# A change to a kernel

A Trainium2 kernel in raw Bass. Each change is traced through the code before it is run; then its result is given, and at the end why.

## The inputs

From the reference program:

~~~python
D_MODEL = 1024
BATCH = 1
SEQ = 256
DEPTH = 2
CTX_LEN = 256
GRID_W = 64
HEAD_DIM = 64
MIX_W = D_MODEL
A_HEADS = D_MODEL // (4 * HEAD_DIM)
A_DK = HEAD_DIM // 2
A_DV = HEAD_DIM
A_W = A_HEADS * HEAD_DIM
B_HEADS = 3 * D_MODEL // (8 * HEAD_DIM)
B_KV_HEADS = 2
B_W = B_HEADS * HEAD_DIM
B_KV_W = B_KV_HEADS * HEAD_DIM
C_HEADS = 3 * D_MODEL // (8 * HEAD_DIM)
C_W = C_HEADS * HEAD_DIM
WIN_H = 8
WIN_W = 16
Q_BLOCK = 128
ROPE_THETA = 10000.0
EPS = 1e-6
SPLIT_SIZES = (A_W, A_W, A_W, A_W, B_W, B_KV_W, B_KV_W, B_W, C_W, C_W, C_W, C_W)
IN_W = sum(SPLIT_SIZES)
N_MIXERS = 2
RMS_EPS = 1e-6
LN_EPS = 1e-5
GMLP_EXPAND = 2
GMLP_WIDTH = GMLP_EXPAND * D_MODEL
GMLP_CHUNK = 128
GMLP_GROUPS = 8
GMLP_GROUP_WIDTH = GMLP_WIDTH // GMLP_GROUPS
HEADS_PER_GROUP = D_MODEL // HEAD_DIM
DILATED_GROUPS = ((128, 1), (512, 4), (2048, 16))
N_DIL_GROUPS = len(DILATED_GROUPS)
ATTN_WIDTH = HEADS_PER_GROUP * HEAD_DIM
ATTN_BLOCK = 128
N_A_LAYERS = (DEPTH + 1) // 2
def setup_inputs(seed=0):
    out = dict(first_inputs(seed))
    for name, value in second_inputs(seed + 1).items():
        if name != "x":
            out[name + "_2"] = value
    return out
def setup_inputs(seed=0):
    import zlib
    import numpy as np
    out = dict(_drawn_inputs(seed))
    spreads = {}
    factors = {'norm_g': 4.282,
     'b_ada': 4.317,
     'diff_q_norm': 8.0,
     'diff_k_norm': 8.0,
     'lambda_q1': 5.256,
     'lambda_k1': 7.892,
     'lambda_q2': 8.0,
     'lambda_k2': 8.0,
     'diff_subln': 6.096,
     'gqa_q_norm': 8.0,
     'gqa_k_norm': 8.0,
     'nat_q_norm': 8.0,
     'nat_k_norm': 8.0,
     'nat_rpb': 8.0,
     'a_ln_b_2': 30.265,
     'norm_post_2': 4.885,
     'a_ln_g_2': 8.0,
     'a_b_s_2': 4.253}
    for name, (base, spread) in spreads.items():
        noise = np.random.default_rng([zlib.crc32(name.encode()), seed]).standard_normal(out[name].shape)
        drawn = base * np.exp(spread * noise) if base else spread * noise
        out[name] = jnp.asarray(drawn.astype(out[name].dtype))
    for name, factor in factors.items():
        out[name] = (out[name] * factor).astype(out[name].dtype)
    return out
~~~

## The kernel

This version passes the check below. Parts that the changes do not touch are left out, as marked.

~~~python
import math
from contextlib import ExitStack
import numpy as np
import concourse.bass as bass
from concourse import mybir
F32 = mybir.dt.float32
F32R = mybir.dt.float32r
ALU = mybir.AluOpType
ACT = mybir.ActivationFunctionType
AX = mybir.AxisListType.X
P = 128
D = 1024
SEQ = 256
KT = D // P
NC = 512
HD = 64
A_HEADS, B_HEADS, B_KV, C_HEADS = 4, 6, 2, 6
EPS = 1e-6
LN_EPS = 1e-5
NEG = -1e30
GRID_W, WIN_H, WIN_W = 64, 8, 16
# ... lines 22 to 33 left out
X_TILES, CTX_TILES = (0, 1), (2, 3)
# ... lines 35 to 40 left out
DIN_COLS = [2 * i for i in range(9)] + [18, 19] + [2 * i + 1 for i in range(9)]
GIN_COLS = [4, 5, 6, 7, 0, 1, 2, 3, 8, 9, 10, 11]
# ... lines 43 to 52 left out
    tt = FIRST_TURNED.get((c, n, k))
# ... lines 54 to 57 left out
    return ALL_TILES if ph in ("in0", "out0", "in1") else X_TILES
# ... lines 59 to 64 left out
RAW = 3
# ... lines 66 to 76 left out
PIECES = (first_pieces() + ada_pieces(1, (4, 5)) + pieces_of("out0") + pieces_of("in1")
# ... lines 78 to 131 left out
    if ph in FIRST_SCORES:
# ... lines 133 to 144 left out
    for i, tt in enumerate(tts):
# ... lines 146 to 161 left out
    def at(self, key):
        assert key not in self.found, (self.name, key)
        self.value += self.step
        self.found[key] = self.value
        return self.sem, self.step
    def seen(self, key):
        if self.known is None:
            return self.sem, self.step
        return self.sem, self.known[self.name][key]
def first_then_second_block(nc, a, out, known):
    counts = {}
    with ExitStack() as ctx:
# ... lines 174 to 221 left out
        y_out = region(14336, (2, D))
# ... lines 223 to 225 left out
        post_gain = x[:, 2, :]
# ... lines 227 to 244 left out
        SS, RS, NM, Z, RZ, NM1 = 0, 8, 12, 16, 224, 24
        DIFF_SS, DIFF_RS, LN_MV, LN_RS, POST_SS, POST_SUM, POST_RS = 32, 48, 64, 68, 70, 74, 76
# ... lines 247 to 250 left out
        def sm(col, n=1):
            return small[:, col:col + n]
# ... lines 253 to 260 left out
        start_loads = {n: sem(f"loaded_{n}", 16) for n in (
            "rows", "x", "ctx", "tab", "mask", "gains", "lambdas", "rpb", "gate_bias", "bias", "ln", "ws",
            "post", "dil_tab", "dil_mask")}
# ... lines 264 to 272 left out
        squares, rstd, normed = sem("squares"), sem("rstd"), sem("normed")
        tpose, scaled_v, scaled_a = sem("tpose"), sem("scaled_v"), sem("scaled_a")
        h_hi_made, h_lo_made = sem("h_hi_made"), sem("h_lo_made")
        projected = sem("projected")
# ... lines 277 to 279 left out
        values_kept = sem("values_kept")
        tabs_made = sem("tabs_made")
        out_scaled, added = sem("out_scaled"), sem("added")
# ... lines 283 to 288 left out
        post_sum, post_v = sem("post_sum"), sem("post_v")
        dil_rope, dil_heads_made = sem("dil_rope"), sem("dil_heads_made")
        def made_heads(u):
            if u[0] == "din":
                return dil_heads_made.seen(u)
            return (heads_made if roped(*u[1:]) else head_scaled).seen(u)
        def ada_whos(name, j):
            return (0,) if name == "ada1" and j >= 4 else (0, 1)
        def ada_used(p):
            return ada_vector.seen((*p, 1, ada_whos(*p[:2])[-1]))
# ... lines 299 to 305 stand in the diff
        def bank_of(*use):
            return banks[bank_for[use]]
        def freed(use):
            kind, rest = use[0], use[1:]
            if kind == "proj":
                return freed_by(*rest)
            if kind == "norm":
                _, ph, tt, half = use
                if ph == "in0":
                    return first_scaled(tt, half)
                return (scaled_v if half == 0 else scaled_a).seen((ph, tt))
            if kind == "y":
                return h_lo_made.seen(rest)
            if kind == "heads":
                return heads_turned.seen(rest)
            if kind == "spatial":
                return gated.seen(rest)
            if kind == "ws":
                return setup_a.seen("ws_turned" + str(rest[0]))
            if kind == "rows":
                return setup_v.seen("cols")
            if kind == "ada":
                return ada_kept.seen(rest)
            if kind == "ada_row":
                return ada_row_made.seen(rest[0])
            if kind == "score":
                return exps.seen(rest)
            if kind == "pT":
                return pT_a.seen(rest[0])
            if kind == "out":
                return y_made.seen(rest[0])
            if kind == "dscore":
                return row_max.seen(("dil", rest[0]))
            if kind == "dpT":
                return pT_a.seen(("dil", *rest))
            assert kind == "dout"
            return y_made.seen(("dil", rest[0]))
        def first_scaled(tt, half):
            return (scaled_a if tt % 2 else scaled_v).seen(("in0", tt, half))
        def freed_by(ph, c, tt):
            u = (ph, c, tt)
            if ph in ("out0", "out1"):
# ... lines 348 to 355 stand in the diff
            if pair == PROJ[ph][1] // 2 - 1:
                return projected.seen((ph, c, tiles_of(ph)[-1]))
            return piece_used.seen(p)
        def place_of(ph, kt):
            return (kt + 8) % 16 if ph == "gout" else kt + 8 if ph == "dout" else kt
        def k_tile(ph, c, kt):
            return (kt + 8) % 16 if ph == "gout" and c == 1 else kt
# ... lines 363 to 370 left out
        def head_span(ph, c, tt):
            if ph in ("in0", "in1") and c in CHUNK_HEADS:
                parts = [kept_columns(ph, c, tt, s[0], s[1]) for s in CHUNK_HEADS[c]]
                parts = [q for q in parts if q]
                return parts[0][0], sum(q[1] for q in parts)
            if ph == "din" and DIN_COLS[c] < 18 and (DIN_COLS[c] // 2) % 3 < 2:
                return 0, NC
# ... lines 378 to 394 left out
        def rope_product(eng, to, source, off, pitch, w, d, table):
            h = d // 2
            turned = bass.AP(source, off + h, [[pitch, P], [d, w // d], [-h, 2], [1, h]])
            return eng.tensor_tensor(to.rearrange("p (n a h) -> p n a h", a=2, h=h), turned,
                                     table.rearrange("p (a h) -> p a h", a=2).unsqueeze(1).broadcast_to([P, w // d, 2, h]),
                                     ALU.mult)
# ... lines 401 to 433 left out
        def weight_source(p):
            ph, c, pair = p
            if ph.startswith("ada"):
                src, col = a["w_ada"][int(ph[3])], c * NC
            elif ph in ("in0", "in1"):
                src, col = a["w_in"][int(ph[2])], c * NC
            elif ph in ("out0", "out1"):
                src, col = a["w_out"][int(ph[3])], c * NC
            elif ph == "gin":
                src, col = a["a_w_in_2"][0], GIN_COLS[c] * NC
            elif ph == "gout":
                src, col = a["a_w_out_2"][0], c * NC
                pair = k_tile(ph, c, 2 * pair) // 2
            elif ph == "din":
                src, col = a["b_w_in_2"][0], DIN_COLS[c] * NC
            else:
                src, col = a["b_w_out_2"][0], c * NC
            return src[pair * 2 * P:(pair + 1) * 2 * P, col:col + NC].rearrange("(k p) n -> p k n", p=P)
        @block.sync
        def _(sp):
# ... lines 454 to 465 left out
            for n, p in enumerate(PIECES):
                if n >= RAW:
                    was = PIECES[n - RAW]
                    if was[0].startswith("ada"):
                        sp.wait_ge(*ada_used(was))
                    else:
                        sp.wait_ge(*weights_hi.seen(was))
                        sp.wait_ge(*weights_lo.seen(was))
# ... lines 474 to 477 left out
                if n == 8:
                    sp.wait_ge(*projected.seen(("in0", 0, 3)))
# ... lines 480 to 489 left out
            for tt in X_TILES:
                for c in range(2):
                    sp.wait_ge(*added.seen(("dout", c, tt)))
                    sp.dma_start(o[tt][:, c * NC:(c + 1) * NC], x[:, tt, c * NC:(c + 1) * NC]).then_inc(*stored.at((tt, c)))
            sp.wait_ge(*stored.seen((1, 1)))
        @block.tensor
        def _(pe):
# ... lines 497 to 569 left out
            def product(ph, c, p, k, tt):
# ... lines 571 to 587 left out
                if last:
                    mm.then_inc(*projected.at((ph, c, tt)))
# ... lines 590 to 604 left out
            def project(ph, between=None, after_piece=None, chunk0=0):
# ... lines 606 to 670 left out
            def attention1(layer):
# ... lines 672 to 707 left out
                def attend(i):
                    u = units[i]
                    _, qt, kind, h = u
                    if h == 0 and qt == 0:
                        c = {"A": 1, "B": 3, "C": 6}[kind]
                        for tt in ALL_TILES:
                            pe.wait_ge(*values_kept.seen((ph, c, tt)))
# ... lines 715 to 743 left out
            def attention2():
# ... lines 745 to 777 left out
                def attend(i):
                    qt, h = units[i]
                    if h in (0, DIL_HEADS // 2) and qt == 0:
                        for c in ([8, 5, 2] if h == 0 else [19, 16, 13]):
                            for tt in X_TILES:
                                pe.wait_ge(*values_kept.seen(("din", c, tt)))
                    for part in range(qt + 1):
                        pe.wait_ge(*freed(("dpT", i, part)))
# ... lines 786 to 892 left out
        def _(act):
# ... lines 894 to 903 left out
            def square(ph, tt, half):
                act.activation(junk, x[:, tt, half * NC:(half + 1) * NC], ACT.Square, accum_out=sm(SS + 2 * tt + half)) \
                    .then_inc(*squares.at((ph, tt, half)))
                act.wait_ge(*squares.seen((ph, tt, half)))
            def norm_tile(ph, tt):
# ... lines 909 to 923 left out
                for half in range(2):
                    if half == 1:
                        act.wait_ge(*scaled_a.seen((ph, tt)))
                    act.activation(hT4(h_hi, ph, half * 4, tt), v[:, half * 512:(half + 1) * 512].rearrange("p (k t) -> p k t", k=4),
                                   ACT.Copy).then_inc(*h_hi_made.at((ph, tt, half)))
# ... lines 929 to 944 left out
            def y_part(ph, tt, q):
                act.wait_ge(*tpose.seen((ph, tt, q)))
                act.activation(hT4(h_hi, ph, q * 4, tt), bank_of("y", ph, tt, q)[:, :].rearrange("p (k t) -> p k t", k=4),
                               ACT.Copy).then_inc(*h_hi_made.at((ph, tt, q)))
            def process_in(ph, c, beside, turned):
                for tt in tiles_of(ph):
# ... lines 951 to 955 left out
                    act.wait_ge(*projected.seen(u))
# ... lines 957 to 976 left out
                    last.then_inc(*values_kept.at(u))
# ... lines 978 to 980 left out
            def square_heads(ph, c, k):
# ... lines 982 to 985 left out
                if span:
# ... lines 987 to 989 left out
                    act.wait_ge(*values_kept.seen(u))
                    a_, b_ = span[0], span[0] + span[1]
                    act.activation(sq[:, a_:b_], heads[u[2]][:, a_:b_], ACT.Square).then_inc(*head_sq.at(u))
            def turned_heads(ph, c, tt):
# ... lines 994 to 1017 left out
                act.activation(dst[:, tile0 + t0:tile0 + t0 + n, tt * P:(tt + 1) * P],
                               bank_of("heads", ph, c, tt)[:, t0 * P:(t0 + n) * P].rearrange("p (k t) -> p k t", k=n),
                               ACT.Copy).then_inc(*heads_turned.at((ph, c, tt)))
            def project(ph, process, after_piece=None, turns=None):
                pairs = PROJ[ph][1] // 2
                tts = tiles_of(ph)
                limit = SPLIT_AT[(ph, 0, 0)] + PROJ[ph][0] * pairs if ph == "in0" else len(SPLITS)
                for c in range(PROJ[ph][0] - (1 if FOLLOWING.get(ph) and pairs <= SPLIT else 0)):
                    for n in range(pairs):
                        p = (ph, c, n)
                        if ph in FOLLOWING and c == PROJ[ph][0] - 1 and n >= pairs - SPLIT:
                            continue
                        at = [turned_at(ph, c, n, k) for k in range(2)]
                        if at[0] and at[0][1] in tts:
                            turned_heads(ph, *at[0])
                        if after_piece:
                            after_piece((p, 0))
                        if ph in ("in0", "in1"):
                            square_heads(ph, c - 1, n + 2)
                        if turns:
                            turns(p)
                        if n < pairs - 1:
                            split_until(min(limit, SPLIT_AT[p] + SPLIT + 1))
                        if n < pairs - 1 and at[1] and at[1][1] in tts:
                            turned_heads(ph, *at[1])
                        if n < pairs - 1 or not after_piece:
                            if n == pairs - 1:
                                split_until(min(limit, SPLIT_AT[p] + SPLIT + (1 if ph in FOLLOWING else 0)))
                                process(ph, c)
                                split_until(min(limit, SPLIT_AT[p] + SPLIT + 1))
                        else:
                            process(ph, c, lambda: after_piece((p, 1)),
                                    lambda: turned_heads(ph, *at[1]) if at[1] and at[1][1] in tts else None)
                            split_until(min(limit, SPLIT_AT[p] + SPLIT + 1))
                            continue
                        if after_piece:
                            after_piece((p, 1))
            def attention1(layer):
# ... lines 1056 to 1079 left out
                def keep_turned(i):
# ... lines 1081 to 1085 left out
                    act.activation(pT[i % 2][:, k0:512], bank_of("pT", u)[:, k0:512], ACT.Copy).then_inc(*pT_a.at(u))
# ... lines 1087 to 1126 left out
            def first_h_hi(tt, half):
                act.wait_ge(*first_scaled(tt, half))
                act.activation(hT4(h_hi, "in0", half * 4, tt), first_vt[half][tt % 2].rearrange("p (k t) -> p k t", k=4),
                               ACT.Copy).then_inc(*h_hi_made.at(("in0", tt, half)))
            def first_scale(tt, half):
# ... lines 1132 to 1136 left out
                for i in range(4):
                    kt = 4 * half + i
                    ins = act.activation(first_vt[half][1][:, i * P:(i + 1) * P], bank_of("norm", "in0", tt, half)[:, i * P:(i + 1) * P],
# ... lines 1140 to 1154 left out
            for layer in range(2):
# ... lines 1156 to 1158 left out
                project(ph, lambda ph, c: None)
                for tt in tiles_of(following):
                    act.wait_ge(*added.seen((ph, 0, tt)))
                    square(following, tt, 0)
                def last_squares(tt):
                    if tt in tiles_of(following):
                        act.wait_ge(*added.seen((ph, 1, tt)))
# ... lines 1166 to 1169 left out
            def process_gin(ph, c):
                if c == 1:
                    for half in range(2):
                        act.wait_ge(*tpose.seen(("ws", half)))
                        act.activation(ws_T[:, half * 4:half * 4 + 4, :], bank_of("ws", half)[:, :].rearrange("p (g t) -> p g t", g=4),
                                       ACT.Copy).then_inc(*setup_a.at("ws_turned" + str(half)))
                for tt in X_TILES:
                    u = (ph, c, tt)
                    act.wait_ge(*projected.seen(u))
                    bank = bank_of("proj", *u)
                    if c < 4:
                        act.activation(gv[:, tt, c * NC:(c + 1) * NC], bank[:, :], ACT.Gelu).then_inc(*values_kept.at(u))
                    elif c < 8:
                        act.activation(gu[:, tt, (c - 4) * NC:(c - 3) * NC], bank[:, :], ACT.Gelu).then_inc(*values_kept.at(u))
                    else:
# ... lines 1185 to 1187 left out
                        act.activation(silu_z[j % 4], bank[:, :], ACT.Silu).then_inc(*values_kept.at(u))
            def gated_turns(p):
                if p in GATED_TURNS:
                    for tt in X_TILES:
                        y_part("gout", tt, GATED_TURNS[p])
            project("gin", process_gin, None, gated_turns)
            def post_tile(ph, c, tt):
# ... lines 1195 to 1202 stand in the diff
                act.activation(junk, bank[:, :], ACT.Square, accum_out=sm(POST_SS + 2 * tt + c)) \
                    .then_inc(*values_kept.at(u))
            def process_post(ph, c):
                for tt in X_TILES:
                    post_tile(ph, c, tt)
            def squares_after_post(tt):
                for half in range(2):
                    act.wait_ge(*added.seen(("gout", half, tt)))
                    square("din", tt, half)
            project("gout", process_post, None, gated_turns)
            end_of("gout", lambda tt: post_tile("gout", 1, tt), squares_after_post)
            def process_din(ph, c, beside, turned):
                col = DIN_COLS[c]
                for tt in X_TILES:
# ... lines 1217 to 1221 left out
                    act.wait_ge(*projected.seen(u))
                    src = bank_of("proj", *u)[:, :]
                    if col >= 18:
                        act.activation(dgate[:, tt, (col - 18) * NC:(col - 17) * NC], src, ACT.Silu).then_inc(*values_kept.at(u))
                    else:
                        act.activation(dvals[:, tt, col // 6, (col % 2) * NC:(col % 2 + 1) * NC], src, ACT.Copy) \
                            .then_inc(*values_kept.at(u))
# ... lines 1229 to 1233 left out
            def dil_keep(i):
                qt = dil_unit(i)[0]
                for part in range(qt + 1):
# ... lines 1237 to 1240 left out
                    act.activation(pT2[i % 2][:, lo:lo + n], bank_of("dpT", i, part)[:, 0:n], ACT.Copy).then_inc(*pT_a.at(("dil", i, part)))
            def dil_step(i):
# ... lines 1243 to 1248 left out
                if i in HALF_TURNED:
                    y_part("dout", HALF_TURNED[i], 0)
            project_with("din", process_din, (dil_step, len(steps_beside("din")), 32))
            for tt in X_TILES:
                y_part("dout", tt, 1)
            project("dout", process_post)
            process_post("dout", 1)
        @block.gpsimd
        def _(pool):
# ... lines 1258 to 1261 left out
                               pattern=[[-1, P]], channel_multiplier=1).then_inc(*setup_p.at("ident"))
            pool.memset(sm(POWER), -0.5).then_inc(*setup_p.at("power"))
            half = sm(POWER)
            def power(out_ap, in_ap, n, scale, eps, done, key):
                pool.tensor_scalar(out_ap, in_ap, scale, eps, ALU.mult, ALU.add).then_inc(*means.at((done.name, key)))
                pool.wait_ge(*means.seen((done.name, key)))
# ... lines 1268 to 1277 stand in the diff
            pool.dma_start(win_mask[:, :], a["window"]).then_inc(*start_loads["mask"].at(0))
            for layer in range(2):
                for name, col, n in (("diff_q_norm", 0, 32), ("diff_k_norm", 32, 32), ("gqa_q_norm", 64, 64),
                                     ("gqa_k_norm", 128, 64), ("nat_q_norm", 192, 64), ("nat_k_norm", 256, 64),
                                     ("diff_subln", SUBLN_AT, 64)):
                    pool.dma_start(gains[:, layer, col:col + n], a[name][layer:layer + 1, :].broadcast_to([P, n])) \
# ... lines 1284 to 1288 left out
            def bias_rows(k):
# ... lines 1290 to 1294 left out
                else:
                    pool.wait_ge(*projected.seen(BIAS_ROWS_AFTER[k]))
# ... lines 1297 to 1304 left out
            def load_bias(layer):
                for i in range(2):
                    pool.wait_ge(*bias_out[i].seen(GRID_W // SKEW_ROWS - 2 + i))
                for b in range(2):
                    for h in range(C_HEADS):
                        line = (layer * C_HEADS + h) * RPB_LINES + 1 - b
                        src = a["bias"][line:line + 6, :, WIN_W:WIN_W + GRID_W].rearrange("m q k -> q m k")
                        pool.dma_start(nat_bias[b * GRID_W:(b + 1) * GRID_W, h, :, :], src) \
                            .then_inc(*start_loads["bias"].at((layer, b, h)))
            def mask_bias(layer):
                pool.wait_ge(*start_loads["bias"].seen((layer, 1, C_HEADS - 1)))
                pool.wait_ge(*start_loads["mask"].seen(0))
                for h in range(C_HEADS):
                    ins = pool.tensor_tensor(nat_bias[:, h, :, :], nat_bias[:, h, :, :],
                                             win_mask[:, :].unsqueeze(1).broadcast_to([P, 6, GRID_W]), ALU.add)
                ins.then_inc(*bias_masked.at(layer))
            def make_tabs(layer):
                pool.wait_ge(*start_loads["tab"].seen(0))
                pool.wait_ge(*setup_v.seen("q_gains"))
                for tt in range(2):
                    for q in range(2):
                        for at, d, g in ((0, 32, 0), (32, 64, 64)):
# ... lines 1327 to 1330 left out
                            pool.tensor_tensor(o1.rearrange("p (a h) -> p a h", a=2), g.rearrange("p (a h) -> p a h", a=2),
                                               cos.unsqueeze(1).broadcast_to([P, 2, h]), ALU.mult)
                            pool.tensor_tensor(o2[:, 0:h], minus_sin, g[:, h:d], ALU.mult)
                            ins = pool.tensor_tensor(o2[:, h:d], sin, g[:, 0:h], ALU.mult)
                ins.then_inc(*tabs_made.at(layer))
            def process_in(ph, c, stages):
# ... lines 1337 to 1339 left out
                for k in stages:
                    if k < len(tts):
# ... lines 1342 to 1345 left out
                        power(rs_of(tts[k] % 2, n), ss_of(tts[k] % 2, n), n, 1.0 / d, EPS, head_rstd, u)
# ... lines 1347 to 1365 left out
            def diff_norm(layer):
                for qt in (ALL_TILES if layer == 0 else X_TILES):
                    pool.wait_ge(*y_made.seen((layer, qt, "A", A_HEADS - 1)))
                    pool.wait_ge(*diff_sum.seen((layer, qt, A_HEADS - 1)))
                    power(sm(DIFF_RS + 4 * qt, 4), sm(DIFF_SS + 4 * qt, 4), 4, 1.0 / HD, EPS, diff_rstd, (layer, qt))
                    y = gate[:, qt, 0:256].rearrange("p (h d) -> p h d", d=HD)
                    sub = gains[:, layer, SUBLN_AT:SUBLN_AT + HD].unsqueeze(1).broadcast_to([P, A_HEADS, HD])
                    pool.tensor_tensor(y, y, sub, ALU.mult).then_inc(*diff_normed.at((layer, qt, "gain")))
                    pool.wait_ge(*diff_normed.seen((layer, qt, "gain")))
                    pool.wait_ge(*diff_rstd.seen((layer, qt)))
                    pool.tensor_tensor(y, y, sm(DIFF_RS + 4 * qt, 4).unsqueeze(2).broadcast_to([P, A_HEADS, HD]), ALU.mult) \
# ... lines 1377 to 1394 left out
            pool.dma_start(post_gain, a["norm_post_2"][0:1, :].broadcast_to([P, D])).then_inc(*start_loads["post"].at(0))
# ... lines 1396 to 1401 left out
            for tt in X_TILES:
                pool.wait_ge(*stats.seen(("aggr", tt)))
                power(sm(LN_RS + tt), sm(LN_MV + 2 * tt + 1), 1, 1.0, LN_EPS, rstd, ("ln", tt))
                pool.wait_ge(*ln_v.seen((tt, "gain")))
                pool.tensor_tensor(gv[:, tt, :], gv[:, tt, :], ln_gb[:, 1, :], ALU.add).then_inc(*ln_p.at(tt))
            def post(ph):
# ... lines 1408 to 1418 stand in the diff
            pool.dma_start(post_gain, a["norm_post_2"][1:2, :].broadcast_to([P, D])).then_inc(*start_loads["post"].at(1))
            for c in range(20):
                for tt in X_TILES:
                    u = ("din", c, tt)
                    if head_span(*u):
                        pool.wait_ge(*dil_rope.seen(u))
                        t = heads[turn_slot(*u)]
                        pool.tensor_tensor(t, t, swapped[tt], ALU.add).then_inc(*dil_heads_made.at(u))
            post("dout")
        @block.vector
        def _(dve):
# ... lines 1430 to 1437 left out
            def ada_products(p):
# ... lines 1439 to 1445 left out
                for k in range(2):
                    for who in ada_whos(name, j):
                        to, w, c = ada_sums[:, who, :], raw[:, slot, k, :], cvec[:, 2 * pair + k, who:who + 1]
                        if pair == 0 and k == 0:
                            dve.tensor_scalar(to, w, c, None, ALU.mult).then_inc(*ada_vector.at((*p, k, who)))
                            continue
                        dve.wait_ge(*ada_vector.seen((*p, 0, who) if k else (name, j, pair - 1, 1, who)))
                        dve.scalar_tensor_tensor(to, w, c, to, ALU.mult, ALU.add).then_inc(*ada_vector.at((*p, k, who)))
            def ada_keep(name, j):
                layer = int(name[3])
                if j < 4:
                    b = 56 + 24 * layer + 4 * j
                    dve.wait_ge(*ada_summed.seen((name, j)))
                    dve.tensor_tensor(ada_cols[:, 4 * j:4 * j + 4, :], bank_of("ada", name, j)[:, 0:8].rearrange("p (k w) -> p k w", w=2),
                                      cols[:, b:b + 4].unsqueeze(2).broadcast_to([P, 4, 2]), ALU.add).then_inc(*ada_kept.at((name, j)))
                if j in (2, 3):
# ... lines 1462 to 1464 left out
                    dve.scalar_tensor_tensor(a_scale[:, k:k + 4, :], ada_cols[:, 8 + k:12 + k, :], 1.0, g, ALU.add, ALU.mult) \
                        .then_inc(*ada_scale_made.at((f"in{layer}", j - 2)))
                if j >= 4:
                    dve.wait_ge(*start_loads["gate_bias"].seen(2))
                    for who in ada_whos(name, j):
                        to = ada_gate[:, 2 * layer + who, (j - 4) * NC:(j - 3) * NC]
                        dve.wait_ge(*ada_summed.seen((name, j, who)))
                        dve.tensor_tensor(to, to, bank_of("ada", name, j, who)[:, :], ALU.add).then_inc(*ada_kept.at((name, j, who)))
            def normalise(ph, tt):
                dve.wait_ge(*rstd.seen((ph, tt)))
                if tt >= 2 and ph != "in0":
                    dve.wait_ge(*tpose.seen((ph, tt - 2, 1)))
                dve.tensor_scalar(first_xn[tt] if ph == "in0" else xn[tt % 2], x[:, tt, :], sm(RS + tt), None, ALU.mult).then_inc(*normed.at((ph, tt)))
            def norm_tile(ph, tt):
# ... lines 1479 to 1484 left out
                for i in range(4):
                    src, dst = bank_of("norm", ph, tt, 0)[:, i * P:(i + 1) * P], v[:, i * P:(i + 1) * P]
# ... lines 1487 to 1518 left out
            def y_part(ph, tt, q):
                dve.wait_ge(*h_hi_made.seen((ph, tt, q)))
                src = bank_of("y", ph, tt, q)[:, :].rearrange("p (k t) -> p k t", k=4)
                dve.tensor_tensor(hT4(h_lo, ph, q * 4, tt), src, hT4(h_hi, ph, q * 4, tt).bitcast(F32), ALU.subtract) \
                    .then_inc(*h_lo_made.at((ph, tt, q)))
            def project(ph, process, after_piece=None):
                pairs = PROJ[ph][1] // 2
                limit = SPLIT_AT[(ph, 0, 0)] + PROJ[ph][0] * pairs if ph == "in0" else len(SPLITS)
                for c in range(PROJ[ph][0] - (1 if FOLLOWING.get(ph) and pairs <= SPLIT else 0)):
                    for n in range(pairs):
                        p = (ph, c, n)
                        if ph in FOLLOWING and c == PROJ[ph][0] - 1 and n >= pairs - SPLIT:
                            continue
                        if after_piece:
                            after_piece((p, 0))
                        first_block = ph in ("in0", "in1")
                        if first_block:
                            process(ph, c - 1, (n + 2,), ("sum",) if n < pairs - 1 else ("sum", "finish"))
                        if p in ADA_READY:
                            ada_keep(*ADA_READY[p])
                        if after_piece:
                            after_piece((p, 1))
                        if first_block and c != 1 and n < pairs - 1:
                            process(ph, c - 1, (n + 2,), ("finish",))
                        if n < pairs - 1:
                            split_until(min(limit, SPLIT_AT[p] + SPLIT + 1))
                        if first_block and c == 1 and n < pairs - 1:
                            process(ph, c - 1, (n + 2,), ("finish",))
                        if p in ADA_BESIDE:
                            ada_products(ADA_BESIDE[p])
                        if n == pairs - 1:
                            split_until(min(limit, SPLIT_AT[p] + SPLIT + (1 if ph in FOLLOWING else 0)))
                            process(ph, c)
                            split_until(min(limit, SPLIT_AT[p] + SPLIT + 1))
# ... lines 1553 to 1598 left out
            def out_tile(ph, c, tt):
                u = (ph, c, tt)
                who = 2 if ph == "out1" else 0 if tt in X_TILES else 1
                dve.wait_ge(*projected.seen(u))
                dve.tensor_tensor(out_part[tt % 2], bank_of("proj", *u)[:, :], ada_gate[:, who, c * NC:(c + 1) * NC], ALU.mult) \
                    .then_inc(*out_scaled.at(u))
                dve.wait_ge(*out_scaled.seen(u))
                dve.tensor_tensor(x[:, tt, c * NC:(c + 1) * NC], x[:, tt, c * NC:(c + 1) * NC], out_part[tt % 2], ALU.add) \
                    .then_inc(*added.at(u))
# ... lines 1608 to 1610 left out
            def attention1(layer):
                units = units_of(layer)
                fill = fill_of(layer)
                def unit_max(u):
                    _, qt, kind, h = u
                    k0 = 0 if qt in X_TILES else 256
                    for m in range(2 if kind == "A" else 1):
# ... lines 1618 to 1620 left out
                        if kind == "C" and qt in X_TILES:
# ... lines 1622 to 1627 left out
                            dve.tensor_tensor_reduce(probs[n % 4][:, 0:256], bank[:, 0:256], near, -1.0, sm(NM1 + n % 4),
                                                     ALU.add, ALU.min, nm_col(u, m)).then_inc(*row_max.at((u, m)))
                        else:
                            dve.tensor_reduce(nm_col(u, m), bank[:, k0:512], AX, ALU.max, negate=True).then_inc(*row_max.at((u, m)))
                def weigh(u):
# ... lines 1633 to 1636 left out
                    if kind == "A":
# ... lines 1638 to 1642 left out
                        dve.tensor_scalar(sm(NM1 + 4), sm(RZ + n % 8 + 1), sm(NLAM + layer), z0, ALU.mult, ALU.mult).then_inc(*recips.at(u))
                        dve.wait_ge(*recips.seen(u))
                        p0, p1 = probs[n % 4][:, k0:512], probs[(n + 1) % 4][:, k0:512]
                        dve.scalar_tensor_tensor(p0, p1, sm(NM1 + 4), p0, ALU.mult, ALU.add).then_inc(*weighed.at(u))
                    elif kind == "C" and qt in X_TILES:
                        dve.wait_ge(*exps.seen((layer, n)))
                        dve.tensor_tensor(z_col(u, 0)[0], z_col(u, 0)[0], z_col(u, 0)[1], ALU.add).then_inc(*weighed.at(u))
# ... lines 1650 to 1689 left out
            def ada_keep_row(j):
# ... lines 1691 to 1694 left out
                dve.tensor_copy(ada_rows[at % 2], bank_of("ada_row", j)[:, :]).then_inc(*ada_row_made.at(j))
            dve.memset(cpad[:, :, :], 0.0).then_inc(*setup_v.at("cpad_zero"))
            dve.wait_ge(*setup_p.seen("ident"))
            dve.tensor_reduce(pick[:, :], ident[:, :].rearrange("p (g w) -> p w g", w=32)[:, 0:2, :], AX, ALU.add).then_inc(*setup_v.at("pick"))
            dve.wait_ge(*setup_t.seen("rows"))
            dve.tensor_copy(cols[:, :], bank_of("rows")[:, 0:ROWS]).then_inc(*setup_v.at("cols"))
# ... lines 1701 to 1764 left out
            for layer in range(2):
                for i in range(2):
                    ins = dve.tensor_tensor_reduce(st(5120 + 32 * (2 * layer + i), 32), lam[:, 2 * i, layer, :], lam[:, 2 * i + 1, layer, :],
                                                   1.0, 0.0, ALU.mult, ALU.add, sm(LAM_SUM + 2 * layer + i))
# ... lines 1769 to 1771 left out
            for layer in range(2):
# ... lines 1773 to 1776 left out
                dve.tensor_scalar(sm(NLAM + layer), sm(NLAM + layer), -lam_init, None, ALU.add).then_inc(*setup_v.at(("nlam", layer)))
            project_with("in0", process_in, attention1(0))
            y_part("out0", ALL_TILES[-1], 1)
            project("out0", process_out)
# ... lines 1781 to 1783 left out
            project("out1", process_out)
            end_of("out1", out_tile)
            def process_gin(ph, c):
                if c < 4:
                    for tt in X_TILES:
                        dve.wait_ge(*values_kept.seen((ph, c, tt)))
                        dve.bn_stats(sm(STATS + 24 * tt + 6 * c, 6), gv[:, tt, c * NC:(c + 1) * NC]).then_inc(*stats.at((c, tt)))
# ... lines 1791 to 1794 left out
                if 6 <= c <= 9:
                    j = c - 6
                    for tt in X_TILES:
                        dve.wait_ge(*spatial.seen((j, tt)))
                        for i in range(2):
                            g = 2 * j + i
                            bank = bank_of("spatial", j, tt)
                            u = gu[:, tt, g * 256:(g + 1) * 256]
                            ins = dve.scalar_tensor_tensor(u, bank[:, i * 256:(i + 1) * 256], cols[:, 48 + g:49 + g], u, ALU.add, ALU.mult)
                        ins.then_inc(*gated.at((j, tt)))
                if c >= 8:
                    for tt in X_TILES:
                        dve.wait_ge(*values_kept.seen((ph, c, tt)))
                        u = gu[:, tt, (c - 8) * NC:(c - 7) * NC]
                        dve.tensor_tensor(u, u, silu_z[((c - 8) * 2 + tt) % 4], ALU.mult).then_inc(*gated.at(("z", c - 8, tt)))
            def layer_norm(place):
                p, k = place
                if k and p in GATED_TURNS:
                    for tt in X_TILES:
                        y_part("gout", tt, GATED_TURNS[p])
                if p[:2] != ("gin", 4) or k == 0:
                    return
                tt = p[2] // 2
                if p[2] % 2 == 0:
                    dve.wait_ge(*rstd.seen(("ln", tt)))
                    dve.tensor_scalar(gv[:, tt, :], gv[:, tt, :], sm(LN_MV + 2 * tt), sm(LN_RS + tt), ALU.subtract, ALU.mult) \
                        .then_inc(*ln_v.at((tt, "scaled")))
                else:
                    dve.wait_ge(*start_loads["ln"].seen(1))
# ... lines 1824 to 1842 stand in the diff
            def process_din(ph, c):
                for tt in X_TILES:
                    u = (ph, c, tt)
                    if not head_span(*u):
                        continue
                    q = (DIN_COLS[c] // 2) % 3
                    bank = bank_of("proj", *u)
                    dve.wait_ge(*projected.seen(u))
# ... lines 1851 to 1854 left out
                    dve.tensor_tensor(heads[turn_slot(*u)].rearrange("p (n d) -> p n d", d=HD), bank[:, :].rearrange("p (n d) -> p n d", d=HD),
                                      tabs[:, t:t + HD].unsqueeze(1).broadcast_to([P, 8, HD]), ALU.mult)
# ... lines 1857 to 1859 left out
                    rope_product(dve, swapped[tt], bank, 0, 512, NC, HD, tabs[:, t + HD:t + 2 * HD]).then_inc(*dil_rope.at(u))
            def dil_max(i):
# ... lines 1862 to 1868 left out
                bank = bank_of("dscore", i, 0)
                if qt == 0:
                    dve.tensor_tensor_reduce(to[:, 0:384].rearrange("p (g k) -> p g k", g=3), bank[:, 0:384].rearrange("p (g k) -> p g k", g=3),
                                             mask, -1.0, -NEG, ALU.add, ALU.min, sm(DNM + i % 4)).then_inc(*row_max.at(("dil", i)))
                else:
                    dve.tensor_tensor_reduce(to[:, 0:512].rearrange("p (g k) -> p g k", g=2), bank[:, 0:512].rearrange("p (g k) -> p g k", g=2),
                                             mask[:, 0:2, :], -1.0, -NEG, ALU.add, ALU.min, sm(NM1)).then_inc(*row_max.at(("dil", i, 0)))
                    dve.wait_ge(*row_max.seen(("dil", i, 0)))
                    dve.tensor_tensor_reduce(to[:, 512:768], bank_of("dscore", i, 1)[:, 0:256], mask[:, 2, :], -1.0, sm(NM1), ALU.add, ALU.min,
                                             sm(DNM + i % 4)).then_inc(*row_max.at(("dil", i)))
            def dil_step(i):
# ... lines 1880 to 1884 left out
                if j >= 0:
# ... lines 1886 to 1889 left out
                    dve.wait_ge(*attended.seen(("dil", j)))
                    g = dgate[:, qt, h * HD:(h + 1) * HD]
                    dve.scalar_tensor_tensor(g, bank_of("dout", j)[:, h % 2 * HD:(h % 2 + 1) * HD], sm(DRZ + j % 4), g, ALU.mult, ALU.mult) \
                        .then_inc(*y_made.at(("dil", j)))
                if i in HALF_TURNED:
                    y_part("dout", HALF_TURNED[i], 0)
# ... lines 1896 to 1902 stand in the diff
_INS = ['x', 'c', 'ctx', 'c_ctx', 'norm_g', 'w_ada', 'b_ada', 'w_in', 'w_out', 'diff_q_norm', 'diff_k_norm',
        'lambda_q1', 'lambda_k1', 'lambda_q2', 'lambda_k2', 'diff_subln', 'gqa_q_norm', 'gqa_k_norm', 'nat_q_norm',
        'nat_k_norm', 'nat_rpb', 'norm_pre_2', 'norm_post_2', 'a_w_in_2', 'a_ln_g_2', 'a_ln_b_2', 'a_w_s_2',
        'a_b_s_2', 'a_w_out_2', 'b_w_in_2', 'b_w_out_2']
def _constants():
    t = np.arange(SEQ)
# ... lines 1909 to 1930 left out
def kernel(**inputs):
# ... lines 1932 to 1935 left out
    def build(known):
        nc = _bacc.Bacc("TRN2", target_bir_lowering=False, num_devices=1)
        a = {n[3:-5]: nc.dram_tensor(n, v.shape, F32, kind="ExternalInput").ap() for n, v in arrays.items()}
        a["bias"] = nc.dram_tensor("bias", (2 * C_HEADS * RPB_LINES, GRID_W, BIAS_W), F32).ap()
        out = nc.dram_tensor("out_0_dram", (1, SEQ, D), F32, kind="ExternalOutput").ap()
# ... lines 1941 to 1945 left out
~~~

## The check

Each version is built for the chip and then run in the instruction-level simulator with its race detector on. The run must end, and the outputs must be finite and agree with the reference within bounds. A version can fail by a data race, a semaphore race, a deadlock, NaN or inf, wrong values, a read of memory that it has not written, or a refusal by the build. The simulator fills memory that was never written with NaN and refuses most reads of bytes that still belong to an earlier tile.

## Change 1, to the kernel above

~~~diff
--- before.py
+++ after.py
@@ -299,7 +299,10 @@
         bank_for, last_in_bank = {}, {}
         def take(eng, bank, *use):
             if bank in last_in_bank:
-                eng.wait_ge(*freed(last_in_bank[bank]))
+                was = last_in_bank[bank]
+                eng.wait_ge(*freed(was))
+                if was[0] == "proj" and was[1] in ("gout", "dout"):
+                    eng.wait_ge(*values_kept.seen(was[1:]))
             last_in_bank[bank] = use
             bank_for[use] = bank
             return banks[bank]
@@ -348,8 +351,8 @@
                 return out_scaled.seen(u)
             if ph == "din" and head_span(*u):
                 return dil_rope.seen(u)
-            if ph in ("gout", "dout") and c == 1:
-                return post_v.seen((ph, tt, 1))
+            if ph in ("gout", "dout"):
+                return post_v.seen(u)
             return values_kept.seen(u)
         def used_last(p):
             ph, c, pair = p
@@ -1195,8 +1198,6 @@
                 u = (ph, c, tt)
                 act.wait_ge(*projected.seen(u))
                 bank = bank_of("proj", *u)
-                if c == 0:
-                    act.activation(y_out[:, tt, 0:NC], bank[:, :], ACT.Copy)
                 prev = (ph, c, tt - 1) if tt else (ph, c - 1, 1)
                 if prev[1] >= 0:
                     act.wait_ge(*values_kept.seen(prev))
@@ -1268,10 +1269,13 @@
                 pool.tensor_tensor(out_ap, out_ap, half.broadcast_to([P, n]), ALU.pow).then_inc(*done.at(key))
             def norm(ph, tiles=None):
                 for tt in tiles or tiles_of(ph):
+                    pool.wait_ge(*squares.seen((ph, tt, 0)))
+                    pool.tensor_scalar(sm(RS + tt), sm(SS + 2 * tt), 1.0 / D, EPS, ALU.mult, ALU.add).then_inc(*rstd.at((ph, tt, "half")))
                     pool.wait_ge(*squares.seen((ph, tt, 1)))
-                    pool.tensor_tensor(sm(RS + tt), sm(SS + 2 * tt), sm(SS + 2 * tt + 1), ALU.add).then_inc(*rstd.at((ph, tt, "sum")))
-                    pool.wait_ge(*rstd.seen((ph, tt, "sum")))
-                    power(sm(RS + tt), sm(RS + tt), 1, 1.0 / D, EPS, rstd, (ph, tt))
+                    pool.wait_ge(*rstd.seen((ph, tt, "half")))
+                    pool.tensor_scalar(sm(RS + tt), sm(SS + 2 * tt + 1), 1.0 / D, sm(RS + tt), ALU.mult, ALU.add).then_inc(*rstd.at((ph, tt, "mean")))
+                    pool.wait_ge(*rstd.seen((ph, tt, "mean")))
+                    pool.tensor_tensor(sm(RS + tt), sm(RS + tt), half, ALU.pow).then_inc(*rstd.at((ph, tt)))
             norm("in0")
             pool.wait_ge(*ada_landed[("ada0", 3, 3)].seen(("ada0", 3, 3)))
             pool.dma_start(base_tab[:, :, :, :], a["rope_1"].rearrange("(t p) a d -> p t a d", p=P)).then_inc(*start_loads["tab"].at(0))
@@ -1408,11 +1412,15 @@
                 for tt in X_TILES:
                     if ph == "gout" and tt:
                         norm("din", (0,))
+                    pool.wait_ge(*values_kept.seen((ph, 0, tt)))
+                    pool.tensor_scalar(sm(POST_SUM + tt), sm(POST_SS + 2 * tt), 1.0 / D, EPS, ALU.mult, ALU.add) \
+                        .then_inc(*post_sum.at((ph, tt, "half")))
                     pool.wait_ge(*values_kept.seen((ph, 1, tt)))
-                    pool.tensor_tensor(sm(POST_SUM + tt), sm(POST_SS + 2 * tt), sm(POST_SS + 2 * tt + 1), ALU.add) \
+                    pool.wait_ge(*post_sum.seen((ph, tt, "half")))
+                    pool.tensor_scalar(sm(POST_RS + tt), sm(POST_SS + 2 * tt + 1), 1.0 / D, sm(POST_SUM + tt), ALU.mult, ALU.add) \
                         .then_inc(*post_sum.at((ph, tt)))
                     pool.wait_ge(*post_sum.seen((ph, tt)))
-                    power(sm(POST_RS + tt), sm(POST_SUM + tt), 1, 1.0 / D, EPS, rstd, (ph, tt))
+                    pool.tensor_tensor(sm(POST_RS + tt), sm(POST_RS + tt), half, ALU.pow).then_inc(*rstd.at((ph, tt)))
             post("gout")
             norm("din", (1,))
             pool.wait_ge(*added.seen(("gout", 1, 1)))
@@ -1824,19 +1832,24 @@
                     dve.wait_ge(*ln_v.seen((tt, "scaled")))
                     dve.tensor_tensor(gv[:, tt, :], gv[:, tt, :], ln_gb[:, 0, :], ALU.mult).then_inc(*ln_v.at((tt, "gain")))
             project("gin", process_gin, layer_norm)
+            def post_weighted(ph, c, tt):
+                u = (ph, c, tt)
+                at = slice(c * NC, (c + 1) * NC)
+                dve.wait_ge(*start_loads["post"].seen(0 if ph == "gout" else 1))
+                dve.wait_ge(*projected.seen(u))
+                dve.tensor_tensor(y_out[:, tt, at], bank_of("proj", *u)[:, :], post_gain[:, at], ALU.mult).then_inc(*post_v.at(u))
             def post_tile(ph, c, tt):
-                if c == 0:
-                    return
-                dve.wait_ge(*start_loads["post"].seen(0 if ph == "gout" else 1))
+                post_weighted(ph, c, tt)
                 dve.wait_ge(*rstd.seen((ph, tt)))
                 for half in range(2):
                     at = slice(half * NC, (half + 1) * NC)
-                    src = bank_of("proj", ph, 1, tt)[:, :] if half else y_out[:, tt, at]
-                    dve.scalar_tensor_tensor(y_out[:, tt, at], src, sm(POST_RS + tt), post_gain[:, at], ALU.mult, ALU.mult) \
-                        .then_inc(*post_v.at((ph, tt, half)))
-                    dve.wait_ge(*post_v.seen((ph, tt, half)))
-                    dve.tensor_tensor(x[:, tt, at], x[:, tt, at], y_out[:, tt, at], ALU.add).then_inc(*added.at((ph, half, tt)))
-            project("gout", lambda ph, c: None, layer_norm)
+                    dve.wait_ge(*post_v.seen((ph, half, tt)))
+                    dve.scalar_tensor_tensor(x[:, tt, at], y_out[:, tt, at], sm(POST_RS + tt), x[:, tt, at], ALU.mult, ALU.add) \
+                        .then_inc(*added.at((ph, half, tt)))
+            def first_half(ph, c):
+                for tt in X_TILES if c == 0 else ():
+                    post_weighted(ph, c, tt)
+            project("gout", first_half, layer_norm)
             end_of("gout", post_tile)
             dve.wait_ge(*start_loads["dil_tab"].seen(0))
             dve.wait_ge(*start_loads["dil_mask"].seen(0))
@@ -1896,7 +1909,7 @@
             project_with("din", process_din, (dil_step, len(steps_beside("din")), 32))
             for tt in X_TILES:
                 y_part("dout", tt, 1)
-            project("dout", lambda ph, c: None)
+            project("dout", first_half)
             for tt in X_TILES:
                 post_tile("dout", 1, tt)
     return {name: c.found for name, c in counts.items()}
~~~

### Trace

1. Hunks in diff order.
   - `take`: adds a second wait, on `values_kept`, when the bank's previous use was a gout or dout projection.
   - `freed_by`: gout and dout banks of both c are now freed by `post_v.seen(u)`, with key (ph, c, tt).
   - ACT `post_tile`: the Copy of the c = 0 bank into `y_out` is removed; the Square stays.
   - Pool `norm`: the sum and `power` become two `tensor_scalar` steps and a pow; `rstd` gains keys "half" and "mean" and loses "sum".
   - Pool `post`: the same form, on `POST_SUM`, `POST_RS` and `post_sum`.
   - DVE: `post_weighted` multiplies the projection bank by `post_gain` into `y_out`; `post_tile` then forms y_out * rstd + x; `first_half` runs c = 0 for gout and dout.

2. Keys in `take`. A projection use is ("proj", ph, c, tt), so `was[1]` is ph and `was[1:]` is (ph, c, tt). ACT increments `values_kept.at(u)` with that key, and DVE increments `post_v.at(u)` with it. The next PE write therefore waits for both readers, and neither a late Square nor a late multiply can be overwritten.

3. Count of `post_v`. gout c = 0 gives (0,0) and (0,1) in `first_half`; `end_of` runs `post_tile` for (1,0) and (1,1). dout gives c = 0 through `first_half`, nothing for c = 1 there, then `post_tile` at c = 1. Each key is set once, so the assert in `at` holds. All increments come from DVE, in program order.

4. Does DVE now stall the pieces that PE needs? In `project`, DVE calls `split_until(... SPLIT_AT[p] + SPLIT ...)` before `process`, so the splits for the rest of chunk 0 precede the new wait on `projected(gout, 0, tt)`. The y turns sit in `after_piece`, before it too. The `out0` processing already has a projected wait at this place in the same order. The exact `SPLIT_AT` values are left out, but the printed order leaves no cycle.

5. Pool `norm`, trip din, tt = 0. It waits `squares(din,0,0)`, writes RS+0 = SS/1024 + eps, and increments "half". It waits `squares(din,0,1)` and "half", computes SS1/1024 + RS, increments "mean", waits, and raises to -0.5. That equals ((SS0+SS1)/1024 + eps)^-0.5. The pointer scalar is an fp32 [P, 1] in SBUF, which Pool may read. The same-queue dependencies have waits. In this function `half` is the POWER column and no loop shadows it. Its memset precedes the waited instructions on the same queue.

6. Is RS overwritten before its former readers finish? The square of half 0 follows `added` of the preceding output projection. That projection consumed h made from the earlier normalised rows, so the old RS reads are behind it.

7. Pool `post`, tt = 0. POST_SUM = SS0/1024 + eps after `values_kept(gout,0,0)`; POST_RS follows `values_kept(gout,1,0)` and the "half" wait; then pow. At tt = 1, `norm("din", (0,))` comes first. It needs ACT squares, which need `added(gout, half, 0)`, which needs `rstd(gout,0)`, already issued, and `post_v` (0,0) and (1,0), issued by DVE without Pool's later work. No cycle.

8. Values and `y_out`. DVE writes columns 0:512 in `first_half` and 512:1024 in `post_tile`, and waits `post_v.seen((ph, half, tt))` before reading each half. The result x + (bank * gain) * rstd is the old product in another association. No reader of the removed ACT copy remains in the printed lines. The other tenants of the region at 14336 are left out. DVE's write follows `projected` of chunk 0, whose PE matmuls needed the complete h.

9. `post_gain`. The first load is issued by Pool before the gin layer-norm work and waited as `start_loads["post"].seen(0)`. The second load follows `added(gout,1,1)`. All four gain multiplies for gout precede that increment, since DVE waits `post_v(gout,1,1)` first. Only then can the semaphore pass from 16 toward 32, so the waits for 16 are not ambiguous. The dout c = 0 use waits for the second load.

10. Who reads the projection bank, and when? ACT has `act.wait_ge(*projected.seen(u))`, then waits `values_kept` of the previous tile, then `act.activation(junk, bank[:, :], ACT.Square, ...)`. DVE has `dve.wait_ge(*projected.seen(u))` and then `tensor_tensor(..., bank_of("proj", *u)[:, :], post_gain ...)`. Before the change DVE read only the c = 1 bank, and only after `rstd(ph,tt)`, which needs `values_kept(ph,1,tt)`, the completion of ACT's Square.

11. Can any new wait order the pair? For u = (gout,0,0), DVE waits `post` load 0 and `projected(u)`; ACT waits `projected(u)`. DVE does not wait `values_kept(u)`, and ACT never waits `post_v(u)`. The `rstd` wait now comes after the bank read, also at c = 1. The two waits in `take` order only PE's later write. Both engines are released by the same PE increment and read all 512 fp32 columns on 128 partitions of one bank, so the overlap is likely, not remote. It recurs at (gout,0,1), (gout,1,0), (gout,1,1) and the four dout tiles.

12. Does read against read matter? The Trainium skill's PSUM page says that any two engines on one bank and quadrant at once collide, a ScalarE read with a VectorE read included, with an error and mostly wrong data. Ordinary data-hazard reasoning would let two reads pass, so the verdict turns on the detector counting bank conflicts among its races. In the printed passing code, shared banks are ordered: `y_part` on DVE waits `h_hi_made`, and the old `post_tile` waited `rstd`. These new pairs lack that order.

13. Weighing. Key counts, arithmetic, buffer reuse by PE and the gain reload close. What remains is the unordered ACT and DVE access to one projection bank, first at (gout,0,0). If the detector treats simultaneous reads of a bank as harmless, nothing else found would stop the version. The forecast is a PSUM bank conflict reported as a race, with real doubt on that point.

Verdict before the run: it fails with a data race (chance of passing: 42 in 100).

### Result

The version failed with a data race.

~~~text
PsumBankConflict: PSUM bank conflict (core 0): DVE READ(bank2) and the earlier Activation READ(bank2) both use PSUM bank 2, partitions 0-31, and nothing orders them: the earlier instruction is Activation instruction #688 and engine DVE is only synchronized with Activation instructions through #687.
Prior Instruction I-9553 : ACT Activation wait:S[projected]>=93 out=[dt.float32@stage_set+4096:[[6144, 128], [1, 512]], dt.float32@small_set+70:[[252, 128], [1, 1]]] in=[dt.float32@bank2_set:[[512, 128], [1, 512]], 0, 1, 0] func=ActivationFunctionType.Square  update:S[values_kept]++1
Current Instruction I-12793 : DVE TensorTensor wait:S[projected]>=93 out=[dt.float32@work_set+14336:[[20736, 128], [1, 512]]] in=[dt.float32@bank2_set:[[512, 128], [1, 512]], dt.float32@x_set+2048:[[4096, 128], [1, 512]]] op=AluOpType.mult  update:S[post_v]++1
~~~

## Trying a fix

Steps 10 and 11 found it: DVE `TensorTensor` I-12793 and ACT `Square` I-9553 both wait `projected` >= 93 and read bank 2, with DVE synchronized only through Activation #687, not #688. `post_weighted` needs a wait on `values_kept` for `u`; that helper serves all eight tiles.

~~~diff
--- before.py
+++ after.py
@@ -1838,4 +1838,5 @@
                 dve.wait_ge(*start_loads["post"].seen(0 if ph == "gout" else 1))
                 dve.wait_ge(*projected.seen(u))
+                dve.wait_ge(*values_kept.seen(u))
                 dve.tensor_tensor(y_out[:, tt, at], bank_of("proj", *u)[:, :], post_gain[:, at], ALU.mult).then_inc(*post_v.at(u))
             def post_tile(ph, c, tt):
~~~

The increment of `values_kept` sits on the Square itself, so each gain multiply now follows ACT's read of its bank, and still need not wait for `rstd`. ACT's Square waits for no `post_v`, and DVE finishes the printed splits before `first_half`, so no cycle is visible. No count changes. The remaining risk is a hidden second fault: another tenant of `y_out`, or the new Pool steps on `RS` and `POST_SUM`. Chance of passing: 83 in 100.

The patched version passed the check.

The run confirms that one wait on `values_kept` orders the reads at all eight tiles, and no hidden fault in `y_out`, `RS` or `POST_SUM` appeared; the patched version was not run on a chip. One `split_until` in `project` is printed after `process`, so not all the printed splits come before `first_half`; the check found no deadlock. The patch cures the fault, giving up only the overlap of the two reads of one bank. The `projected` wait before it and the added `values_kept` wait in `take` are now implied, and could go.

## Why change 1 failed

The deciding rule is in the message and in the Trainium skill's PSUM page: two engines may not use one bank and quadrant at once, reads included. That page measured error status 1004 and mostly wrong read data for ScalarE against VectorE reads, so a run on a chip would end with that error, and mostly wrong data would be read, when the two overlap.

Before the change, DVE read only the c = 1 bank, behind `rstd`, and took c = 0 from ACT's SBUF copy.

The trace in hindsight. The forecast was right. Steps 10 and 11 decided it, naming the first pair, (gout, 0, 0), which the offsets and the count of 93 in the message fit. Step 4 partly rests on left-out lines: the `SPLIT_AT` values, and `process_out`, whose body is not printed. Step 8 notes that other tenants of the region at 14336 are left out. The result settles the doubt of steps 12 and 13: the detector does count two reads of one bank as a conflict. The message shows one of the eight pairs that step 11 counts. The patched version keeps the split mean arithmetic of steps 5 and 7, and it passed.

To carry over. When a change lets a second engine use a PSUM bank directly, for a read or a write, look for a wait, or a chain of waits, that puts one engine's access after the completion of the other's, in either order, unless the two use different quadrants. A shared wait on the matmul, or waits by the bank's next writer on both readers, leave the two reads unordered.
